# A change to a kernel

A Trainium2 kernel in Tile. Each change is traced through the code before it is run; then its result is given, and at the end why.

## The inputs

From the reference program:

~~~python
D_MODEL = 1024
BATCH = 1
SEQ = 512
DEPTH = 1
PLE_DIM = 256
HEAD_DIM = 64
BRANCH_WIDTH = D_MODEL // 2
N_BRANCHES = 3
NSA_HEADS = BRANCH_WIDTH // HEAD_DIM
NSA_KV_GROUPS = 2
NSA_HPG = NSA_HEADS // NSA_KV_GROUPS
NSA_KV_WIDTH = NSA_KV_GROUPS * HEAD_DIM
NSA_GATE_WIDTH = 3 * NSA_HEADS
CMP_BLOCK = 32
CMP_STRIDE = 16
CMP_HIDDEN = 2 * HEAD_DIM
SEL_BLOCK = 64
SEL_TOPK = 16
WINDOW = 512
Q_BLOCK = 128
SG_GROUPS = 8
SG_CHUNK = 128
RWKV_HEADS = BRANCH_WIDTH // HEAD_DIM
DECAY_LORA = 64
AAA_LORA = 64
RK_SHIFT_WIDTH = 3 * BRANCH_WIDTH + DECAY_LORA + AAA_LORA
IN_SIZES = (BRANCH_WIDTH, 6 * NSA_KV_WIDTH, NSA_GATE_WIDTH, BRANCH_WIDTH,
            BRANCH_WIDTH, BRANCH_WIDTH, BRANCH_WIDTH,
            RK_SHIFT_WIDTH, BRANCH_WIDTH, N_BRANCHES * D_MODEL)
N_IN = 7 * BRANCH_WIDTH + 6 * NSA_KV_WIDTH + NSA_GATE_WIDTH + RK_SHIFT_WIDTH + N_BRANCHES * D_MODEL
NORM_EPS = 1e-6
LN_EPS = 1e-5
GN_EPS = 64e-5
MASK_NEG = -1e30
FORCE_BONUS = 1e4
~~~

The reference program's inputs, by name, type and shape:

~~~text
x: float32 [1, 512, 1024]
p: float32 [1, 1, 512, 256]
norm_g: float32 [1, 1024]
w_in: float32 [1, 1024, 9112]
cmp_w1: float32 [1, 2, 32, 64, 128]
cmp_w2: float32 [1, 2, 128, 64]
cmp_pe: float32 [1, 2, 32, 64]
sg_ln_g: float32 [1, 512]
sg_ln_b: float32 [1, 512]
sg_w: float32 [1, 8, 128, 128]
sg_b: float32 [1, 8, 128]
rk_mu: float32 [1, 1664]
rk_w0: float32 [1, 512]
rk_w2: float32 [1, 64, 512]
rk_a0: float32 [1, 512]
rk_a2: float32 [1, 64, 512]
rk_kk: float32 [1, 8, 64]
rk_ka: float32 [1, 8, 64]
rk_rk: float32 [1, 8, 64]
rk_lnx_g: float32 [1, 512]
rk_lnx_b: float32 [1, 512]
w_branch: float32 [1, 3, 512, 1024]
w_o: float32 [1, 1024, 1024]
ple_norm_g: float32 [1, 1024]
w_ple_gate: float32 [1, 1024, 1024]
w_ple_proj: float32 [1, 256, 1024]
final_norm_g: float32 [1024]
~~~

## The kernel

This version passes the check below.

~~~python
import math
from contextlib import ExitStack
import concourse.bass as bass
import concourse.tile as tile
from concourse import mybir
from concourse.masks import make_identity
from concourse._compat import with_exitstack
F32 = mybir.dt.float32
R = mybir.dt.float32r
BF = mybir.dt.bfloat16
AF = mybir.ActivationFunctionType
OP = mybir.AluOpType
AX = mybir.AxisListType
PSUM = bass.MemoryType.PSUM
NEG = -1e30
WE, NR, NH, NL = 1024,2,3,3
C0 = math.exp(-0.5)
O_NQ, O_NKC, O_NVC, O_NKS, O_NVS, O_NKW, O_NVW = 0, 512, 640, 768, 896, 1024, 1152
O_NZ, O_SU, O_SV, O_SZ, O_RS, O_RZ, O_MG = 1304, 1816, 2328, 2840, 3352, 5016, 5528
def f(ap):
    return ap.bitcast(F32)
@with_exitstack
def hybrid_kernel(ctx, tc, x, p, norm_g, w_in, cmp_w1, cmp_w2, cmp_pe, sg_ln_g, sg_ln_b, sg_w, sg_b,
                  rk_mu, rk_w0, rk_w2, rk_a0, rk_a2, rk_kk, rk_ka, rk_rk, rk_lnx_g, rk_lnx_b,
                  w_branch, w_o, ple_norm_g, w_ple_gate, w_ple_proj, final_norm_g, out, dbg=None):
    nc = tc.nc
    V, S, G, PE, SY = nc.vector, nc.scalar, nc.gpsimd, nc.tensor, nc.sync
    x, p, w_in = x[0], p[0, 0], w_in[0]
    w_branch, w_o, w_pg, w_pp = w_branch[0], w_o[0], w_ple_gate[0], w_ple_proj[0]
    out = out[0]
    def dump(name, ap):
        if dbg is not None and name in dbg:
            SY.dma_start(dbg[name], ap)
    const = ctx.enter_context(tc.tile_pool(name="const", bufs=1))
    wp = ctx.enter_context(tc.tile_pool(name="wp", bufs=2))
    kp_ctx = ExitStack()
    keep = kp_ctx.enter_context(tc.tile_pool(name="keep", bufs=1))
    pmm = ctx.enter_context(tc.tile_pool(name="pmm", bufs=2, space=PSUM))
    def mm(o, a, b, start, stop, **kw):
        PE.matmul(o, a, b, start=start, stop=stop, **kw)
    ph_ = {"l": V}
    def wload(segs, nk):
        n = sum(s[2] for s in segs)
        m = nk * n
        raw = wp.tile([128, WE], F32, tag="wr", name="wr", bufs=NR)
        h = wp.tile([128, WE], R, tag="wh", name="wh", bufs=NH)
        l = wp.tile([128, WE], R, tag="wl", name="wl", bufs=NL)
        v = raw[:, :m].rearrange("p (k n) -> p k n", n=n)
        o = 0
        for w, c0, cn, k0 in segs:
            SY.dma_start(v[:, :, o:o + cn], w.rearrange("(k p) c -> p k c", p=128)[:, k0:k0 + nk, c0:c0 + cn])
            o += cn
        S.copy(h[:, :m], raw[:, :m])
        ph_["l"].tensor_tensor(l[:, :m], raw[:, :m], f(h[:, :m]), OP.subtract)
        return (h[:, :m].rearrange("p (k n) -> p k n", n=n), l[:, :m].rearrange("p (k n) -> p k n", n=n))
    def wparts(segs, nk):
        per = WE // sum(s[2] for s in segs)
        hs, ls = [], []
        for k0 in range(0, nk, per):
            kn = min(per, nk - k0)
            h, l = wload([(w, c0, cn, k0) for w, c0, cn in segs], kn)
            for k in range(kn):
                hs.append(h[:, k, :])
                ls.append(l[:, k, :])
        return hs, ls
    ident = const.tile([128, 128], F32, name="ident")
    make_identity(nc, ident)
    identb = const.tile([128, 128], BF, name="identb")
    V.tensor_copy(identb, ident)
    trib = const.tile([128, 128], BF, name="trib")
    G.memset(trib, 0.0)
    G.affine_select(out=trib, in_=trib, pattern=[[-1, 128]], compare_op=OP.is_ge, fill=NEG, base=0,
                    channel_multiplier=1)
    cmask = const.tile([128, 4, 32], F32, name="cmask")
    G.memset(cmask, 0.0)
    G.affine_select(out=cmask, in_=cmask, pattern=[[128, 4], [-16, 32]], compare_op=OP.is_ge, fill=NEG,
                    base=-31, channel_multiplier=1)
    rowm = const.tile([128, 1], F32, name="rowm")
    G.memset(rowm, 1.0)
    G.affine_select(out=rowm, in_=rowm, pattern=[[0, 1]], compare_op=OP.is_ge, fill=0.0, base=-31,
                    channel_multiplier=1)
    gmask = const.tile([128, 2, 64], F32, name="gmask")
    G.memset(gmask, 1.0)
    for r in (0, 64):
        for ar in range(2):
            G.affine_select(out=gmask[r:r + 64, ar, :], in_=gmask[r:r + 64, ar, :], pattern=[[1, 64]],
                            compare_op=OP.is_ge, fill=0.0, base=ar - 1, channel_multiplier=-1)
    smask = const.tile([128, 8, 64], F32, name="smask")
    G.memset(smask, 1.0)
    G.memset(smask[:, :, 0:1], 0.0)
    tri = const.tile([128, 128], F32, name="tri")
    G.memset(tri, 1.0)
    G.affine_select(out=tri, in_=tri, pattern=[[1, 128]], compare_op=OP.is_ge, fill=0.0, base=0,
                    channel_multiplier=-1)
    mhalf = const.tile([128, 32], F32, name="mhalf")
    G.memset(mhalf, -0.5)
    bones = const.tile([128, 128], F32, name="bones")
    G.memset(bones, 0.0)
    G.memset(bones[0:64, 0:64], 1.0)
    G.memset(bones[64:128, 64:128], 1.0)
    hind = const.tile([128, 4, 8], F32, name="hind")
    G.memset(hind, 0.0)
    for q in range(4):
        for e in range(2):
            G.memset(hind[e * 64:e * 64 + 64, q, 2 * q + e:2 * q + e + 1], 1.0)
    prow = const.tile([128, 128], F32, name="prow")
    G.memset(prow, 0.0)
    pcol = {}
    row = 0
    pls = []
    for nm, src in (("norm_g", norm_g), ("mu", rk_mu), ("w0", rk_w0), ("a0", rk_a0),
                    ("kk", rk_kk.rearrange("o h j -> o (h j)")), ("ka", rk_ka.rearrange("o h j -> o (h j)")),
                    ("rk", rk_rk.rearrange("o h j -> o (h j)")), ("lnx_g", rk_lnx_g), ("lnx_b", rk_lnx_b),
                    ("ple_g", ple_norm_g), ("sg_b", sg_b.rearrange("o g t -> o (g t)"))):
        n = src.shape[1] // 128
        pls.append((prow[row:row + n, :], src[0].rearrange("(a b) -> a b", b=128)))
        pcol[nm] = row
        row += n
    pcol["pe"] = row
    for kv in range(2):
        for lh in range(2):
            pls.append((prow[row + kv * 16:row + kv * 16 + 16, lh * 64:lh * 64 + 64],
                        cmp_pe[0, kv, lh * 16:lh * 16 + 16, :]))
    row += 32
    assert row <= 128
    def load_params():
        for o, i in pls:
            S.dma_start(o, i)
    par = const.tile([128, 128], F32, name="par")
    def pc(nm, i=0, n=1):
        return par[:, pcol[nm] + i:pcol[nm] + i + n]
    hp_ctx = ExitStack()
    hp = hp_ctx.enter_context(tc.tile_pool(name="hp", bufs=1, side="right"))
    hH = hp.tile([128, 8, 512], R, name="hH")
    hL = hp.tile([128, 8, 512], R, name="hL")
    def fm_block(c0, n, evac, w=None, srcH=None, srcL=None, nk=8, pool=None):
        hs, ls = wparts([(w_in if w is None else w, c0, n)], nk)
        sH, sL = (hH, hL) if srcH is None else (srcH, srcL)
        ps = pmm.tile([128, 512], F32, tag="mm", name="mm_ps")
        for k in range(nk):
            mm(ps[:n], hs[k], sH[:, k, :], k == 0, False)
            mm(ps[:n], hs[k], sL[:, k, :], False, False)
            mm(ps[:n], ls[k], sH[:, k, :], False, k == nk - 1)
        evac(ps)
    def tm_chunk(segs, srcH, srcL, nk, evac):
        n = sum(s[2] for s in segs)
        hs, ls = wparts(segs, nk)
        for t in range(4):
            ts = slice(t * 128, (t + 1) * 128)
            ps = pmm.tile([128, 512], F32, tag="mm", name="mm_ps")
            for k in range(nk):
                mm(ps[:, :n], srcH[:, k, ts], hs[k], k == 0, False)
                mm(ps[:, :n], srcH[:, k, ts], ls[k], False, False)
                mm(ps[:, :n], srcL[:, k, ts], hs[k], False, k == nk - 1)
            evac(t, ps)
    xp_ctx = ExitStack()
    xp = xp_ctx.enter_context(tc.tile_pool(name="xp", bufs=1))
    xps = xp_ctx.enter_context(tc.tile_pool(name="xps", bufs=2, space=PSUM))
    pt = xp.tile([128, 4, 256], F32, name="pt")
    SY.dma_start(pt, p.rearrange("(t q) d -> q t d", q=128))
    xs_ = xp.tile([128, 4, 1024], F32, name="xs_")
    ssx = xp.tile([128, 4], F32, name="ssx")
    rsx = xp.tile([128, 4], F32, name="rsx")
    for t in range(4):
        S.dma_start(xs_[:, t, :], x[t * 128:(t + 1) * 128, :])
    load_params()
    dr = {}
    for nm, w in (("su", 512), ("sv", 512), ("sz", 512), ("pp", 1024)):
        dr[nm] = tc.dram_tile([512, w], F32, name="dr_" + nm)
    pH = xp.tile([128, 2, 512], R, name="pH")
    pL = xp.tile([128, 2, 512], R, name="pL")
    for k in range(2):
        ps = xps.tile([128, 512], F32, tag="xt", name="pt_ps")
        for t in range(4):
            PE.transpose(ps[:, t * 128:(t + 1) * 128], pt[:, t, k * 128:(k + 1) * 128], ident)
        S.copy(pH[:, k, :], ps)
        V.tensor_tensor(pL[:, k, :], ps, f(pH[:, k, :]), OP.subtract)
    for cc in range(2):
        def ev_p(t, ps, cc=cc):
            st = xp.tile([128, 512], F32, tag="pst", name="pst", bufs=3)
            S.copy(st, ps)
            SY.dma_start(dr["pp"][t * 128:(t + 1) * 128, cc * 512:cc * 512 + 512], st)
        tm_chunk([(w_pp, cc * 512, 512)], pH, pL, 2, ev_p)
    pp_ps = xps.tile([128, 128], F32, tag="xt", name="par_ps")
    PE.transpose(pp_ps, prow, ident)
    V.tensor_copy(par, pp_ps)
    for t in range(4):
        ts = slice(t * 128, (t + 1) * 128)
        sqj = xp.tile([128, 1024], F32, tag="sqj", name="sqj", bufs=2)
        S.activation(sqj, xs_[:, t, :], AF.Square, accum_out=ssx[:, t:t + 1])
        V.tensor_scalar(rsx[:, t:t + 1], ssx[:, t:t + 1], 1.0 / 1024, 1e-6, op0=OP.mult, op1=OP.add)
        G.tensor_tensor(rsx[:, t:t + 1], rsx[:, t:t + 1], mhalf[:, 0:1], OP.pow)
        V.tensor_scalar(xs_[:, t, :], xs_[:, t, :], rsx[:, t:t + 1], None, op0=OP.mult)
        for a in range(2):
            ks = slice(4 * a, 4 * a + 4)
            ps = xps.tile([128, 4, 128], F32, tag="xt", name="xt_ps")
            for k in range(4):
                PE.transpose(ps[:, k, :], xs_[:, t, (4 * a + k) * 128:(4 * a + k + 1) * 128], ident)
            tg = xp.tile([128, 4, 128], F32, tag="tg", name="tg", bufs=2)
            V.tensor_tensor(tg, ps, pc("norm_g", 4 * a, 4).unsqueeze(2).to_broadcast([128, 4, 128]), OP.mult)
            S.copy(hH[:, ks, ts], tg)
            V.tensor_tensor(hL[:, ks, ts], tg, f(hH[:, ks, ts]), OP.subtract)
    xp_ctx.close()
    hw = const.tile([128, 3, 4], F32, name="hw")
    V.tensor_scalar(hw[:, 0, :], pc("w0", 0, 4), 0.5, None, op0=OP.mult)
    V.tensor_scalar(hw[:, 1, :], pc("a0", 0, 4), 0.5, None, op0=OP.mult)
    V.tensor_scalar(hw[:, 2, :], pc("ka", 0, 4), 0.5, None, op0=OP.mult)
    kam = const.tile([128, 4], F32, name="kam")
    V.tensor_scalar(kam, hw[:, 2, :], -1.0, 1.0, op0=OP.mult, op1=OP.add)
    nsaY = keep.tile([128, 4, 512], F32, name="nsaY")
    AR = keep.tile([128, 2, 4, 512], F32, name="AR")
    kt_, rt = AR[:, 0], AR[:, 1]
    vt = keep.tile([128, 4, 512], F32, name="vt")
    wla = keep.tile([128, 512], F32, name="wla")
    nsa_ctx = ExitStack()
    nsa = nsa_ctx.enter_context(tc.tile_pool(name="nsa", bufs=1))
    qst = nsa.tile([128, 4, 2, 512], R, name="qst")
    kst = [nsa.tile([128, 2, 2, 512], R, name=f"kst{b}") for b in range(2)]
    vst = nsa.tile([128, 4, 2, 2, 128], R, name="vst")
    kcst = nsa.tile([128, 2, 64], R, name="kcst")
    vcst = nsa.tile([32, 2, 128], R, name="vcst")
    gate = nsa.tile([128, 4, 24], F32, name="gate")
    cp_ctx = ExitStack()
    cpp = cp_ctx.enter_context(tc.tile_pool(name="cpp", bufs=1))
    cps = cp_ctx.enter_context(tc.tile_pool(name="cps", bufs=1, space=PSUM))
    kc2 = cpp.tile([128, 2, 2, 512], F32, name="kc2")
    def ev_v(t, ps):
        pv = ps[:, 0:256].rearrange("p (b g d) -> p b g d", b=2, g=2)
        S.copy(vst[:, t, :, :, 0:64], pv)
        V.tensor_tensor(vst[:, t, :, :, 64:128], pv, f(vst[:, t, :, :, 0:64]), OP.subtract)
        S.activation(gate[:, t, :], ps[:, 256:280], AF.Tanh, scale=0.5)
        V.tensor_scalar(gate[:, t, :], gate[:, t, :], 0.5, 0.5, op0=OP.mult, op1=OP.add)
    tm_chunk([(w_in, O_NVS, 128), (w_in, O_NVW, 152)], hH, hL, 8, ev_v)
    ph_["l"] = G
    for q in range(4):
        def ev_q(ps, q=q):
            S.activation(qst[0:64, q, 0, :], ps[0:64], AF.Copy, scale=0.125)
            S.activation(qst[64:128, q, 1, :], ps[64:128], AF.Copy, scale=0.125)
            V.scalar_tensor_tensor(qst[64:128, q, 0, :], ps[0:64], 0.125, f(qst[0:64, q, 0, :]),
                                   op0=OP.mult, op1=OP.subtract)
            V.scalar_tensor_tensor(qst[0:64, q, 1, :], ps[64:128], 0.125, f(qst[64:128, q, 1, :]),
                                   op0=OP.mult, op1=OP.subtract)
        fm_block(O_NQ + 128 * q, 128, ev_q)
    G.memset(kc2[64:128, :, :, 496:512], 0.0)
    for kv in range(2):
        def ev_c(ps, kv=kv):
            for g in range(2):
                S.copy(kc2[0:64, kv, g, :], ps[g * 64:g * 64 + 64, :])
                S.copy(kc2[64:128, kv, g, 0:496], ps[g * 64:g * 64 + 64, 16:512])
        fm_block(O_NKC + 128 * kv, 128, ev_c)
    for b in range(2):
        def ev_k(ps, b=b):
            K = kst[b]
            for g in range(2):
                a, o = (slice(0, 64), slice(64, 128)) if g == 0 else (slice(64, 128), slice(0, 64))
                S.copy(K[a, g, 0, :], ps[a])
                S.copy(K[o, g, 0, :], ps[a])
                V.tensor_tensor(K[a, g, 1, :], ps[a], f(K[a, g, 0, :]), OP.subtract)
                V.tensor_tensor(K[o, g, 1, :], ps[a], f(K[a, g, 0, :]), OP.subtract)
        fm_block((O_NKS, O_NKW)[b], 128, ev_k)
    w2t = cpp.tile([128, 2, 128], F32, name="w2t")
    for kv in range(2):
        for d in range(2):
            SY.dma_start(w2t[:, kv, d * 64:d * 64 + 64], cmp_w2[0, kv])
    for kv in range(2):
        w1t = cpp.tile([128, 16, 128], F32, tag="w1t", name="w1t")
        for lh in range(2):
            SY.dma_start(w1t[lh * 64:lh * 64 + 64], cmp_w1[0, kv, lh * 16:lh * 16 + 16].rearrange("l d h -> d l h"))
        blk = cpp.tile([128, 16, 64], F32, tag="blk", name="blk")
        src = kc2[:, kv].rearrange("p g (n l) -> p l (g n)", l=16)
        V.tensor_tensor(blk, src, pc("pe", kv * 16, 16).unsqueeze(2).to_broadcast([128, 16, 64]), OP.add)
        hid = cps.tile([128, 64], F32, tag="hid", name="hid")
        for l in range(16):
            mm(hid, w1t[:, l, :], blk[:, l, :], l == 0, l == 15)
        th = cpp.tile([128, 64], F32, tag="th", name="th")
        S.activation(th, hid, AF.Tanh, scale=0.5)
        sl = cpp.tile([128, 64], F32, tag="sl", name="sl")
        V.scalar_tensor_tensor(sl, th, 1.0, hid, op0=OP.add, op1=OP.mult)
        if kv == 0:
            pk = cps.tile([128, 64], F32, tag="pk", name="pk")
            mm(pk, w2t[:, 0, :], sl, True, True)
            S.activation(kcst[:, 0, :], pk, AF.Copy, scale=0.5)
            V.scalar_tensor_tensor(kcst[:, 1, :], pk, 0.5, f(kcst[:, 0, :]), op0=OP.mult, op1=OP.subtract)
        else:
            for g in range(2):
                pk = cps.tile([32, 64], F32, tag="pk", name="pk")
                mm(pk, sl[:, g * 32:g * 32 + 32], w2t[:, 1, 0:64], True, True)
                S.activation(vcst[:, g, 0:64], pk, AF.Copy, scale=0.5)
                V.scalar_tensor_tensor(vcst[:, g, 64:128], pk, 0.5, f(vcst[:, g, 0:64]),
                                       op0=OP.mult, op1=OP.subtract)
    cp_ctx.close()
    at_ctx = ExitStack()
    ap_ = at_ctx.enter_context(tc.tile_pool(name="att", bufs=2))
    aps = at_ctx.enter_context(tc.tile_pool(name="aps", bufs=1, space=PSUM))
    for i in range(4):
        isl = slice(i * 128, (i + 1) * 128)
        W = (i + 1) * 128
        sc = aps.tile([128, 8, 32], F32, tag="pt", name="sc_c", bufs=2)
        for h in range(8):
            g = h // 4
            mm(sc[:, h, :], qst[:, h // 2, h % 2, isl], kcst[:, 0, g * 32:g * 32 + 32], True, False)
            mm(sc[:, h, :], qst[:, h // 2, h % 2, isl], kcst[:, 1, g * 32:g * 32 + 32], False, True)
        pcm = ap_.tile([128, 8, 32], F32, tag="pcm", name="pcm")
        mx8 = ap_.tile([128, 8], F32, tag="mx8", name="mx8")
        sm8 = ap_.tile([128, 8], F32, tag="sm8", name="sm8")
        V.tensor_tensor(pcm, sc, cmask[:, i:i + 1, :].to_broadcast([128, 8, 32]), OP.add)
        V.tensor_reduce(mx8, pcm, axis=AX.X, op=OP.max)
        V.tensor_tensor(pcm, pcm, mx8.unsqueeze(2).to_broadcast([128, 8, 32]), OP.subtract)
        S.activation(pcm, pcm, AF.Exp)
        V.tensor_reduce(sm8, pcm, axis=AX.X, op=OP.add)
        V.reciprocal(sm8, sm8)
        gv = gate[:, i, :].rearrange("p (h b) -> p b h", b=3)
        if i == 0:
            V.scalar_tensor_tensor(sm8, sm8, rowm, gv[:, 0, :], op0=OP.mult, op1=OP.mult)
        else:
            V.tensor_tensor(sm8, sm8, gv[:, 0, :], OP.mult)
        V.tensor_tensor(pcm, pcm, sm8.unsqueeze(2).to_broadcast([128, 8, 32]), OP.mult)
        for g in range(2):
            o_ps = aps.tile([128, 512], F32, tag="o", name="o_ps", bufs=2)
            first = True
            for b in range(2):
                P = ap_.tile([128, 4, 512], F32, tag="P", name="P")
                mx = ap_.tile([128, 4], F32, tag="mx", name="mx")
                sm = ap_.tile([128, 4], F32, tag="sm", name="sm")
                for hh in range(4):
                    h = g * 4 + hh
                    s_ps = aps.tile([128, 512], F32, tag="s", name="s_ps", bufs=2)
                    qs = qst[:, h // 2, h % 2, isl]
                    mm(s_ps[:, :W], qs, kst[b][:, g, 0, :W], True, False)
                    mm(s_ps[:, :W], qs, kst[b][:, g, 1, :W], False, False)
                    mm(s_ps[:, i * 128:W], identb, trib, False, True)
                    V.tensor_reduce(mx[:, hh:hh + 1], s_ps[:, :W], axis=AX.X, op=OP.max, negate=True)
                    S.activation(P[:, hh, :W], s_ps[:, :W], AF.Exp, bias=mx[:, hh:hh + 1],
                                 accum_out=sm[:, hh:hh + 1])
                V.reciprocal(sm, sm)
                V.tensor_tensor(sm, sm, gv[:, 1 + b, g * 4:g * 4 + 4], OP.mult)
                for hh in range(4):
                    V.tensor_scalar(P[:, hh, :W], P[:, hh, :W], sm[:, hh:hh + 1], None, op0=OP.mult)
                for kt in range(i + 1):
                    p_ps = aps.tile([128, 512], F32, tag="pt", name="p_ps", bufs=2)
                    for hh in range(4):
                        PE.transpose(p_ps[:, hh * 128:hh * 128 + 128], P[:, hh, kt * 128:kt * 128 + 128], ident)
                    ph = ap_.tile([128, 512], R, tag="ph", name="ph", bufs=3)
                    pl = ap_.tile([128, 512], R, tag="pl", name="pl", bufs=3)
                    S.copy(ph, p_ps)
                    V.tensor_tensor(pl, p_ps, f(ph), OP.subtract)
                    mm(o_ps, vst[:, kt, b, g, :], ph, first, False)
                    first = False
                    mm(o_ps[0:64], vst[:, kt, b, g, 0:64], pl, False, False)
            p_ps = aps.tile([128, 512], F32, tag="pt", name="p_ps", bufs=2)
            for hh in range(4):
                PE.transpose(p_ps[0:32, hh * 128:hh * 128 + 128], pcm[:, g * 4 + hh, :], ident)
            ph = ap_.tile([128, 512], R, tag="ph", name="ph", bufs=3)
            pl = ap_.tile([128, 512], R, tag="pl", name="pl", bufs=3)
            S.copy(ph[0:32], p_ps[0:32])
            V.tensor_tensor(pl[0:32], p_ps[0:32], f(ph[0:32]), OP.subtract)
            mm(o_ps[0:64], vcst[:, g, 0:64], pl[0:32], False, False)
            mm(o_ps, vcst[:, g, :], ph[0:32], False, True)
            ot = ap_.tile([64, 512], F32, tag="ot", name="ot")
            S.copy(ot, o_ps[64:128])
            o4 = o_ps.rearrange("p (a e t) -> p a e t", a=2, e=2)
            t4 = ot.rearrange("p (a e t) -> p a e t", a=2, e=2)
            for e in range(2):
                V.tensor_tensor(nsaY[e * 64:e * 64 + 64, 2 * g:2 * g + 2, isl], o4[0:64, :, e, :], t4[:, :, e, :],
                                OP.add)
    at_ctx.close()
    nsa_ctx.close()
    dump("nsaY", nsaY)
    sh_ctx = ExitStack()
    shp = sh_ctx.enter_context(tc.tile_pool(name="shp", bufs=1, side="right"))
    Sb = [shp.tile([128, 513], F32, name=f"Sb{i}") for i in range(2)]
    for i in range(2):
        G.memset(Sb[i][:, 0:1], 0.0)
    for b in range(13):
        def ev_s(ps, b=b):
            sb = Sb[b % 2]
            S.copy(sb[:, 1:513], ps)
            d = shp.tile([128, 512], F32, tag="d", name="d", bufs=2)
            G.tensor_tensor(d, sb[:, 0:512], sb[:, 1:513], OP.subtract)
            o = (rt, kt_, vt)[b // 4][:, b % 4, :] if b < 12 else wla
            V.scalar_tensor_tensor(o, d, pc("mu", b), sb[:, 1:513], op0=OP.mult, op1=OP.add)
        fm_block(O_RS + 128 * b, 128, ev_s)
    sh_ctx.close()
    dump("rt", rt)
    dump("kt", kt_)
    dump("vt", vt)
    st_ctx = ExitStack()
    stp = st_ctx.enter_context(tc.tile_pool(name="stp", bufs=2))
    rk_ctx = ExitStack()
    rp = rk_ctx.enter_context(tc.tile_pool(name="rp", bufs=1))
    rps = rk_ctx.enter_context(tc.tile_pool(name="rps", bufs=1, space=PSUM))
    Gt = rp.tile([128, 2, 4, 8, 2, 64], F32, name="Gt")
    SV = rp.tile([128, 8, 2, 4, 64], F32, name="SV")
    BKt = rp.tile([128, 8, 4, 2, 64], F32, name="BKt")
    Dt = rp.tile([128, 4, 8], F32, name="Dt")
    G.memset(SV[0:64, 0, 0], 0.0)
    G.memset(SV[64:128, 0, 1], 0.0)
    pr_ctx = ExitStack()
    pr = pr_ctx.enter_context(tc.tile_pool(name="pr", bufs=1))
    w2s = pr.tile([128, 512], F32, name="w2s")
    SY.dma_start(w2s[0:64], rk_w2[0])
    SY.dma_start(w2s[64:128], rk_a2[0])
    S.activation(wla[0:64], wla[0:64], AF.Tanh)
    for t in range(4):
        ps = rps.tile([128, 4, 128], F32, tag="g", name="v_ps", bufs=2)
        for q in range(4):
            PE.transpose(ps[:, q, :], vt[:, q, t * 128:(t + 1) * 128], ident)
        for u in range(2):
            c = 2 * t + u
            S.copy(SV[64:128, c, 0], ps[u * 64:u * 64 + 64, :, 0:64])
            S.copy(SV[0:64, c, 1], ps[u * 64:u * 64 + 64, :, 64:128])
    ss_ps = rps.tile([128, 4, 8], F32, tag="g", name="ss_ps", bufs=2)
    sqs = []
    for q in range(4):
        sq = pr.tile([128, 512], F32, tag=("sig", "cum", "E2", "ta")[q], name="sq")
        S.activation(sq, kt_[:, q, :], AF.Square, scale=pc("kk", q))
        sqs.append(sq)
    for t in range(4):
        for q in range(4):
            mm(ss_ps[:, t, :], sqs[q][:, t * 128:(t + 1) * 128], hind[:, q, :], q == 0, q == 3)
    rin = pr.tile([128, 4, 8], F32, name="rin")
    V.tensor_scalar(rin, ss_ps, 1e-24, None, op0=OP.max)
    G.tensor_tensor(rin, rin, mhalf.rearrange("p (a b) -> p a b", b=8), OP.pow)
    hi = pr.tile([40, 4, 128], R, name="hi")
    rT = pr.tile([40, 512], R, name="rT")
    V.memset(f(hi), 0.0)
    V.memset(f(rT), 0.0)
    hi_ps = rps.tile([8, 4, 128], F32, tag="g", name="hi_ps", bufs=2)
    for q in range(4):
        PE.transpose(hi_ps[:, q, :], hind[:, q, :], ident)
    S.copy(hi[0:8], hi_ps)
    S.copy(hi[32:40], hi_ps)
    rT_ps = rps.tile([8, 512], F32, tag="g", name="rT_ps", bufs=2)
    for t in range(4):
        PE.transpose(rT_ps[:, t * 128:(t + 1) * 128], rin[:, t, :], ident)
    S.copy(rT[0:8], rT_ps)
    V.tensor_tensor(rT[32:40], rT_ps, f(rT[0:8]), OP.subtract)
    for q in range(4):
        def tl(nm, shape=(128, 512), bufs=1):
            return pr.tile(list(shape), F32, tag=nm, name=nm, bufs=bufs)
        zw = rps.tile([128, 512], F32, tag="g", name="zw", bufs=2)
        mm(zw, w2s[0:64, q * 128:(q + 1) * 128], wla[0:64], True, True)
        sig = tl("sig")
        S.activation(sig, zw, AF.Tanh, scale=0.5, bias=hw[:, 0, q:q + 1])
        V.tensor_scalar(sig, sig, 0.5, 0.5, op0=OP.mult, op1=OP.add)
        cum = tl("cum")
        V.tensor_tensor_scan(cum, smask.rearrange("p a b -> p (a b)"), sig, 0.0, op0=OP.mult, op1=OP.add)
        E1 = tl("E1", (128, 8, 65))
        G.memset(E1[:, :, 0:1], 1.0)
        cumv = cum.rearrange("p (c t) -> p c t", t=64)
        S.activation(E1[:, :, 1:65], cumv, AF.Exp, scale=-C0)
        E2 = tl("E2")
        S.activation(E2, cum, AF.Exp, scale=C0)
        G.tensor_copy(Dt[:, q, :], E1[:, :, 64])
        za = rps.tile([128, 512], F32, tag="g", name="za", bufs=2)
        mm(za, w2s[64:128, q * 128:(q + 1) * 128], wla[64:128], True, True)
        ta = tl("ta")
        S.activation(ta, za, AF.Tanh, scale=0.5, bias=hw[:, 1, q:q + 1])
        m1 = tl("m1")
        V.tensor_scalar(m1, ta, hw[:, 2, q:q + 1], kam[:, q:q + 1], op0=OP.mult, op1=OP.add)
        V.tensor_scalar(ta, ta, 0.5, 0.5, op0=OP.mult, op1=OP.add)
        ri = rps.tile([128, 512], F32, tag="g", name="ri", bufs=2)
        mm(ri, hi[:, q, :], rT, True, True)
        kkn = tl("kkn")
        V.scalar_tensor_tensor(kkn, kt_[:, q, :], pc("kk", q), ri, op0=OP.mult, op1=OP.mult)
        V.tensor_tensor(m1, kt_[:, q, :], m1, OP.mult)
        v3 = lambda a: a.rearrange("p (c t) -> p c t", t=64)
        V.scalar_tensor_tensor(v3(kt_[:, q, :]), v3(kkn), -1.0, E1[:, :, 0:64], op0=OP.mult, op1=OP.mult)
        G.tensor_tensor(kkn, kkn, ta, OP.mult)
        bk = pr.tile([128, 8, 3, 64], F32, tag="bk", name="bk")
        V.tensor_tensor(bk[:, :, 1, :], v3(m1), v3(E2), OP.mult)
        V.tensor_tensor(bk[:, :, 0, :], v3(kkn), v3(E2), OP.mult)
        S.copy(bk[64:128, :, 2, :], bk[64:128, :, 0, :])
        G.tensor_tensor(m1, rt[:, q, :], m1, OP.mult)
        V.tensor_tensor(v3(rt[:, q, :]), v3(rt[:, q, :]), E1[:, :, 1:65], OP.mult)
        bor = pr.tile([128, 128], F32, tag="bor", name="bor")
        V.tensor_scalar(bor, bones, pc("rk", q), None, op0=OP.mult)
        bo = rps.tile([128, 512], F32, tag="g", name="bo", bufs=2)
        mm(bo, bor, m1, True, True)
        V.tensor_tensor(vt[:, q, :], bo, vt[:, q, :], OP.mult)
        for e in range(2):
            r0 = e * 64
            for c0 in (0, 4):
                ps = rps.tile([128, 4, 2, 64], F32, tag="g", name="g_ps", bufs=2)
                for c in range(c0, c0 + 4):
                    cs = slice(c * 64, c * 64 + 64)
                    st = bk[r0:r0 + 64, c, e:e + 2, :].rearrange("p s t -> p (s t)")
                    mm(ps[:, c - c0], st, AR[r0:r0 + 64, :, q, cs], True, True)
                V.tensor_tensor(Gt[:, e, q, c0:c0 + 4], ps,
                                gmask.unsqueeze(1).to_broadcast([128, 4, 2, 64]), OP.mult)
        bkp = bk[:, :, 0:2, :]
        V.tensor_tensor(bkp, bkp, E1[:, :, 64:65].unsqueeze(3).to_broadcast([128, 8, 2, 64]), OP.mult)
        for c0 in (0, 4):
            ps = rps.tile([128, 4, 128], F32, tag="g", name="bk_ps", bufs=2)
            for c in range(c0, c0 + 4):
                PE.transpose(ps[:, c - c0, :], bkp[:, c].rearrange("p s t -> p (s t)"), ident)
            S.copy(BKt[:, c0:c0 + 4, q, 0, :], ps[:, :, 0:64])
            S.copy(BKt[0:64, c0:c0 + 4, q, 1, :], ps[64:128, :, 64:128])
            S.copy(BKt[64:128, c0:c0 + 4, q, 1, :], ps[0:64, :, 64:128])
    pr_ctx.close()
    dump("Gt", Gt)
    dump("BKt", BKt)
    ch_ctx = ExitStack()
    iv = ch_ctx.enter_context(tc.tile_pool(name="iv", bufs=1))
    Ml = iv.tile([128, 32, 32], F32, name="Ml")
    Xl = iv.tile([128, 32, 32], F32, name="Xl")
    tmp = iv.tile([128, 1024], F32, name="itmp")
    X11 = tmp.rearrange("p (a b) -> p a b", b=32)
    Tt = Ml
    XT = iv.tile([128, 32, 64], F32, name="XT")
    G.memset(XT, 0.0)
    def pview(Q):
        e, blk = Q // 2, Q % 2
        return Gt[32 * Q:32 * Q + 32, e, :, :, 0, 32 * blk:32 * blk + 32].rearrange("p q c t -> p t (q c)")
    for Q in range(4):
        V.transpose(Ml[32 * Q:32 * Q + 32], pview(Q))
    G.memset(Xl, 0.0)
    G.memset(Xl.rearrange("p a b -> p (a b)")[:, 0:1024:33], 1.0)
    for s in range(31):
        n, j = 31 - s, s + 1
        tv = tmp[:, :n * j].rearrange("p (a b) -> p a b", b=j)
        V.tensor_tensor(tv, Ml[:, s + 1:32, s:s + 1].to_broadcast([128, n, j]),
                        Xl[:, s:s + 1, 0:j].to_broadcast([128, n, j]), OP.mult)
        V.tensor_tensor(Xl[:, s + 1:32, 0:j], Xl[:, s + 1:32, 0:j], tv, OP.add)
    for Q in range(4):
        blk = Q % 2
        rs = slice(32 * Q, 32 * Q + 32)
        V.transpose(XT[rs, :, 32 * blk:32 * blk + 32].rearrange("p a t -> p t a"), Xl[rs])
        if blk == 0:
            V.transpose(X11[rs].rearrange("p a t -> p t a"), Xl[rs].rearrange("p t s -> p s t"))
    iv_ps = [rps.tile([128, 16, 32], F32, tag=f"y{a}", name="iv_ps") for a in range(2)]
    for e in range(2):
        a = slice(e * 64, e * 64 + 32)
        o = slice(e * 64 + 32, e * 64 + 64)
        for m in range(32):
            mm(iv_ps[m // 16][o, m % 16, :], Gt[a, e, m // 8, m % 8, 0, 32:64], X11[a, m, :], True, True)
        for w in range(2):
            (S.copy if e else V.tensor_copy)(Tt[o, 16 * w:16 * w + 16, :], iv_ps[w][o])
    for e in range(2):
        a = slice(e * 64, e * 64 + 32)
        o = slice(e * 64 + 32, e * 64 + 64)
        for m in range(32):
            mm(iv_ps[m // 16][a, m % 16, :], Tt[o, m, :], XT[o, m, 32:64], True, True)
        for w in range(2):
            (S.copy if e else V.tensor_copy)(XT[a, 16 * w:16 * w + 16, 32:64], iv_ps[w][a])
    for e in range(2):
        rs = slice(e * 64, e * 64 + 64)
        S.copy(Gt[rs, e, :, :, 0, :], kt_[rs].rearrange("p q (c t) -> p q c t", t=64))
    dump("XT", XT)
    own = [slice(0, 64), slice(64, 128)]
    for c in range(8):
        cs = slice(c * 64, c * 64 + 64)
        u = c % 2
        ur = slice(u * 64, u * 64 + 64)
        if u == 0:
            Yp = [rps.tile([128, 4, 64], F32, tag=f"y{e}", name="Yp") for e in range(2)]
        r_ps = rps.tile([128, 4, 64], F32, tag="ch", name="r_ps", bufs=2)
        for q in range(4):
            for e in range(2):
                mm(r_ps[own[e], q, :], Gt[:, e, q, c, 0, :], SV[:, c, e, q, :], True, True)
        for q in range(4):
            for e in range(2):
                mm(Yp[e][ur, q, :], rt[own[e], q, cs], SV[own[e], c, e, q, :], q == 0, False,
                   skip_group_check=True)
        if c < 7:
            ds = iv.tile([128, 4, 64], F32, tag="ds", name="ds", bufs=2)
            for e in range(2):
                G.tensor_tensor(ds[own[e]], SV[own[e], c, e],
                                Dt[own[e], :, c:c + 1].to_broadcast([64, 4, 64]), OP.mult)
        r_sb = iv.tile([128, 4, 64], F32, tag="r_sb", name="r_sb", bufs=2)
        S.copy(r_sb, r_ps)
        u_ps = rps.tile([128, 4, 64], F32, tag="ch", name="u_ps", bufs=2)
        for q in range(4):
            for e in range(2):
                mm(u_ps[own[e], q, :], XT[own[e], q * 8 + c, :], r_sb[own[e], q, :], True, True)
        V.tensor_copy(SV[own[0], c, 0], u_ps[own[0]])
        S.copy(SV[own[1], c, 1], u_ps[own[1]])
        if c < 7:
            s_ps = rps.tile([128, 4, 64], F32, tag="ch", name="st_ps", bufs=2)
            for q in range(4):
                for e in range(2):
                    mm(s_ps[own[e], q, :], BKt[:, c, q, e, :], SV[:, c, e, q, :], True, True)
            for e in range(2):
                V.tensor_tensor(SV[own[e], c + 1, e], ds[own[e]], s_ps[own[e]], OP.add)
        for q in range(4):
            for e in range(2):
                mm(Yp[e][ur, q, :], Gt[:, e, q, c, 1, :], SV[:, c, e, q, :], False, q == 3,
                   skip_group_check=True)
        if u == 1:
            t = c // 2
            ts = slice(t * 128, (t + 1) * 128)
            mu = iv.tile([128, 4, 2], F32, tag="mu", name="mu", bufs=2)
            yc = iv.tile([128, 4, 2, 64], F32, tag="yc", name="yc", bufs=2)
            for e in range(2):
                V.tensor_reduce(mu[:, :, e], Yp[e], axis=AX.X, op=OP.add)
            V.tensor_scalar(mu, mu, 1.0 / 64, None, op0=OP.mult)
            for e in range(2):
                V.tensor_tensor(yc[:, :, e, :], Yp[e], mu[:, :, e].unsqueeze(2).to_broadcast([128, 4, 64]),
                                OP.subtract)
            ysq = iv.tile([128, 4, 2, 64], F32, tag="ysq", name="ysq", bufs=1)
            S.activation(ysq, yc, AF.Square)
            va = iv.tile([128, 4, 2], F32, tag="va", name="va", bufs=2)
            V.tensor_reduce(va, ysq, axis=AX.X, op=OP.add)
            V.tensor_scalar(va, va, 1.0 / 64, 64e-5, op0=OP.mult, op1=OP.add)
            G.tensor_tensor(va, va, mhalf[:, 0:8].rearrange("p (a b) -> p a b", b=2), OP.pow)
            V.tensor_tensor(yc, yc, va.unsqueeze(3).to_broadcast([128, 4, 2, 64]), OP.mult)
            ps = rps.tile([128, 4, 128], F32, tag="g", name="yt_ps", bufs=2)
            for q in range(4):
                PE.transpose(ps[:, q, :], yc[:, q].rearrange("p e i -> p (e i)"), ident)
            for q in range(4):
                V.scalar_tensor_tensor(vt[:, q, ts], ps[:, q, :], pc("lnx_g", q), vt[:, q, ts],
                                       op0=OP.mult, op1=OP.add)
    ch_ctx.close()
    rk_ctx.close()
    dump("vt2", vt)
    for nm, off in (("su", O_SU), ("sv", O_SV), ("sz", O_SZ)):
        for hf in range(2):
            def ev_t(t, ps, nm=nm, hf=hf):
                st = stp.tile([128, 512], F32, tag="st", name="st")
                S.copy(st[:, 0:256], ps[:, 0:256])
                SY.dma_start(dr[nm][t * 128:(t + 1) * 128, hf * 256:hf * 256 + 256], st[:, 0:256])
            tm_chunk([(w_in, off + 256 * hf, 256)], hH, hL, 8, ev_t)
    for q in range(4):
        def ev_z(ps, q=q):
            st = stp.tile([128, 512], F32, tag="st", name="st")
            S.activation(st, ps, AF.Tanh, scale=0.5)
            V.scalar_tensor_tensor(st, st, 1.0, ps, op0=OP.add, op1=OP.mult)
            G.tensor_tensor(nsaY[:, q, :], nsaY[:, q, :], st, OP.mult)
        fm_block(O_NZ + 128 * q, 128, ev_z)
    st_ctx.close()
    ph_["l"] = V
    yp_ctx = ExitStack()
    yp = yp_ctx.enter_context(tc.tile_pool(name="yp", bufs=2, side="right"))
    mg_ctx = ExitStack()
    gp = mg_ctx.enter_context(tc.tile_pool(name="gp", bufs=2, side="right"))
    gps = mg_ctx.enter_context(tc.tile_pool(name="gps", bufs=2, space=PSUM))
    macc = gp.tile([128, 8, 512], F32, name="macc", bufs=1)
    def ytiles():
        return (yp.tile([128, 4, 512], R, tag="ysH", name="ysH"), yp.tile([128, 4, 512], R, tag="ysL", name="ysL"))
    def merge(b, yH, yL, fin):
        for m in range(8):
            sg = gp.tile([128, 512], F32, tag="sg", name="sg")
            fm_block(O_MG + b * 1024 + m * 128, 128, lambda ps: S.activation(sg, ps, AF.Sigmoid))
            hs, ls = wparts([(w_branch[b], m * 128, 128)], 4)
            ps = gps.tile([128, 512], F32, tag="br", name="br_ps")
            for k in range(4):
                mm(ps, hs[k], yH[:, k, :], k == 0, False)
                mm(ps, hs[k], yL[:, k, :], False, False)
                mm(ps, ls[k], yH[:, k, :], False, k == 3)
            if b == 0:
                V.tensor_tensor(macc[:, m, :], sg, ps, OP.mult)
            else:
                V.tensor_tensor(sg, sg, ps, OP.mult)
                G.tensor_tensor(macc[:, m, :], macc[:, m, :], sg, OP.add)
            fin(m)
    y0H, y0L = ytiles()
    for q in range(4):
        S.activation(y0H[:, q, :], nsaY[:, q, :], AF.Copy, scale=0.5)
        V.scalar_tensor_tensor(y0L[:, q, :], nsaY[:, q, :], 0.5, f(y0H[:, q, :]), op0=OP.mult, op1=OP.subtract)
    sg_ctx = ExitStack()
    sp = sg_ctx.enter_context(tc.tile_pool(name="sp", bufs=2))
    sps = sg_ctx.enter_context(tc.tile_pool(name="sps", bufs=2, space=PSUM))
    lng = sp.tile([128, 512], F32, tag="lng", name="lng", bufs=1)
    lnb = sp.tile([128, 512], F32, tag="lnb", name="lnb", bufs=1)
    SY.dma_start(lng, sg_ln_g.to_broadcast([128, 512]))
    SY.dma_start(lnb, sg_ln_b.to_broadcast([128, 512]))
    wsr = sp.tile([128, 8, 128], F32, tag="wsr", name="wsr", bufs=1)
    SY.dma_start(wsr, sg_w[0].rearrange("g t s -> t g s"))
    wsT = sp.tile([128, 8, 128], F32, tag="wsT", name="wsT", bufs=1)
    for a in range(2):
        ps = sps.tile([128, 4, 128], F32, tag="ps", name="ws_ps")
        for g in range(4):
            PE.transpose(ps[:, g, :], wsr[:, 4 * a + g, :], ident)
        V.tensor_tensor(wsT[:, 4 * a:4 * a + 4, :], ps, tri.unsqueeze(1).to_broadcast([128, 4, 128]), OP.mult)
    vn = sp.tile([128, 4, 512], F32, tag="vn", name="vn", bufs=1)
    us = sp.tile([128, 4, 512], F32, tag="us", name="us", bufs=1)
    mv = sp.tile([128, 4, 2], F32, tag="mv", name="mv", bufs=1)
    for t in range(4):
        rows = slice(t * 128, (t + 1) * 128)
        SY.dma_start(us[:, t, :], dr["su"][rows, :])
        SY.dma_start(vn[:, t, :], dr["sv"][rows, :])
        bs = sp.tile([128, 6], F32, tag="bs", name="bs")
        V.bn_stats(bs, vn[:, t, :])
        V.bn_aggr(mv[:, t, :], bs)
    rs4 = sp.tile([128, 4], F32, tag="rs4", name="rs4", bufs=1)
    V.tensor_scalar(rs4, mv[:, :, 1], 1e-5, None, op0=OP.add)
    G.tensor_tensor(rs4, rs4, mhalf[:, 0:4], OP.pow)
    for t in range(4):
        V.tensor_scalar(vn[:, t, :], vn[:, t, :], mv[:, t, 0:1], rs4[:, t:t + 1], op0=OP.subtract, op1=OP.mult)
        G.tensor_tensor(vn[:, t, :], vn[:, t, :], lng, OP.mult)
        V.tensor_tensor(vn[:, t, :], vn[:, t, :], lnb, OP.add)
    y1H, y1L = ytiles()
    for g in range(8):
        ps = sps.tile([128, 4, 64], F32, tag="ps", name="mx_ps")
        mm(ps, wsT[:, g, :], vn[:, :, g * 64:g * 64 + 64], True, True)
        V.scalar_tensor_tensor(us[:, :, g * 64:g * 64 + 64], ps, pc("sg_b", g), us[:, :, g * 64:g * 64 + 64],
                               op0=OP.add, op1=OP.mult)
    for t in range(4):
        rows = slice(t * 128, (t + 1) * 128)
        z = sp.tile([128, 512], F32, tag="z", name="z")
        SY.dma_start(z, dr["sz"][rows, :])
        zs = sp.tile([128, 512], F32, tag="zs", name="zs")
        S.activation(zs, z, AF.Sigmoid)
        G.tensor_tensor(zs, zs, z, OP.mult)
        V.tensor_tensor(us[:, t, :], us[:, t, :], zs, OP.mult)
    for q in range(4):
        ps = sps.tile([128, 512], F32, tag="ps", name="ut_ps")
        for t in range(4):
            PE.transpose(ps[:, t * 128:(t + 1) * 128], us[:, t, q * 128:(q + 1) * 128], ident)
        S.copy(y1H[:, q, :], ps)
        V.tensor_tensor(y1L[:, q, :], ps, f(y1H[:, q, :]), OP.subtract)
    sg_ctx.close()
    merge(0, y0H, y0L, lambda m: None)
    y2H, y2L = ytiles()
    for q in range(4):
        def ev_r(ps, q=q):
            zs = gp.tile([128, 512], F32, tag="sg", name="zs")
            S.activation(zs, ps, AF.Sigmoid)
            V.tensor_tensor(zs, zs, ps, OP.mult)
            V.scalar_tensor_tensor(vt[:, q, :], vt[:, q, :], pc("lnx_b", q), zs, op0=OP.add, op1=OP.mult)
            S.copy(y2H[:, q, :], vt[:, q, :])
            V.tensor_tensor(y2L[:, q, :], vt[:, q, :], f(y2H[:, q, :]), OP.subtract)
        fm_block(O_RZ + 128 * q, 128, ev_r)
    merge(1, y1H, y1L, lambda m: None)
    kp_ctx.close()
    mp = ctx.enter_context(tc.tile_pool(name="mp", bufs=1))
    mH = mp.tile([128, 8, 512], R, name="mH")
    mL = mp.tile([128, 8, 512], R, name="mL")
    ep = ctx.enter_context(tc.tile_pool(name="ep", bufs=1))
    x1 = ep.tile([128, 4, 1024], F32, name="x1")
    pp = ep.tile([128, 4, 1024], F32, name="pp")
    fg = ep.tile([128, 1024], F32, name="fg")
    for t in range(4):
        S.dma_start(x1[:, t, :], x[t * 128:(t + 1) * 128, :])
        S.dma_start(pp[:, t, :], dr["pp"][t * 128:(t + 1) * 128, :])
    S.dma_start(fg, final_norm_g.unsqueeze(0).to_broadcast([128, 1024]))
    def fin(m):
        S.copy(mH[:, m, :], macc[:, m, :])
        V.tensor_tensor(mL[:, m, :], macc[:, m, :], f(mH[:, m, :]), OP.subtract)
    merge(2, y2H, y2L, fin)
    mg_ctx.close()
    yp_ctx.close()
    hp_ctx.close()
    eps = ctx.enter_context(tc.tile_pool(name="eps", bufs=2, space=PSUM))
    e2 = ctx.enter_context(tc.tile_pool(name="e2", bufs=1, side="right"))
    for cc in range(4):
        def ev_o(t, ps, cc=cc):
            V.tensor_tensor(x1[:, t, cc * 256:cc * 256 + 256], ps[:, 0:256], x1[:, t, cc * 256:cc * 256 + 256],
                            OP.add)
        tm_chunk([(w_o, cc * 256, 256)], mH, mL, 8, ev_o)
    hT2 = e2.tile([128, 8, 512], R, name="hT2")
    lT2 = e2.tile([128, 8, 512], R, name="lT2")
    s1 = e2.tile([128, 4], F32, name="s1")
    s2 = e2.tile([128, 4, 4], F32, name="s2")
    s3 = e2.tile([128, 4], F32, name="s3")
    for t in range(4):
        ts = slice(t * 128, (t + 1) * 128)
        sqj = e2.tile([128, 1024], F32, tag="sqj", name="sqj")
        S.activation(sqj, x1[:, t, :], AF.Square, accum_out=s1[:, t:t + 1])
        V.tensor_scalar(s1[:, t:t + 1], s1[:, t:t + 1], 1.0 / 1024, 1e-6, op0=OP.mult, op1=OP.add)
        G.tensor_tensor(s1[:, t:t + 1], s1[:, t:t + 1], mhalf[:, 0:1], OP.pow)
        for a in range(2):
            ps = eps.tile([128, 4, 128], F32, tag="tp", name="x1_ps")
            for k in range(4):
                PE.transpose(ps[:, k, :], x1[:, t, (4 * a + k) * 128:(4 * a + k + 1) * 128], ident)
            tg = e2.tile([128, 4, 128], F32, tag="tg", name="tg", bufs=2)
            V.tensor_tensor(tg, ps, pc("ple_g", 4 * a, 4).unsqueeze(2).to_broadcast([128, 4, 128]), OP.mult)
            S.copy(hT2[:, 4 * a:4 * a + 4, ts], tg)
            V.tensor_tensor(lT2[:, 4 * a:4 * a + 4, ts], tg, f(hT2[:, 4 * a:4 * a + 4, ts]), OP.subtract)
    for cc in range(4):
        cs = slice(cc * 256, cc * 256 + 256)
        def ev_g(t, ps, cc=cc, cs=cs):
            gt = e2.tile([128, 256], F32, tag="gt", name="gt", bufs=2)
            S.activation(gt, ps[:, 0:256], AF.Sigmoid, scale=s1[:, t:t + 1])
            V.tensor_tensor(gt, gt, pp[:, t, cs], OP.mult)
            V.tensor_tensor(x1[:, t, cs], x1[:, t, cs], gt, OP.add)
            sq = e2.tile([128, 256], F32, tag="sq", name="sq", bufs=2)
            S.activation(sq, x1[:, t, cs], AF.Square, accum_out=s2[:, t, cc:cc + 1])
            if cc == 3:
                V.tensor_reduce(s3[:, t:t + 1], s2[:, t, :], axis=AX.X, op=OP.add)
                V.tensor_scalar(s3[:, t:t + 1], s3[:, t:t + 1], 1.0 / 1024, 1e-6, op0=OP.mult, op1=OP.add)
                G.tensor_tensor(s3[:, t:t + 1], s3[:, t:t + 1], mhalf[:, 0:1], OP.pow)
                V.scalar_tensor_tensor(x1[:, t, :], x1[:, t, :], s3[:, t:t + 1], fg, op0=OP.mult, op1=OP.mult)
                SY.dma_start(out[t * 128:(t + 1) * 128, :], x1[:, t, :])
        tm_chunk([(w_pg, cc * 256, 256)], hT2, lT2, 8, ev_g)
_INS = ['x', 'p', 'norm_g', 'w_in', 'cmp_w1', 'cmp_w2', 'cmp_pe', 'sg_ln_g', 'sg_ln_b', 'sg_w', 'sg_b',
        'rk_mu', 'rk_w0', 'rk_w2', 'rk_a0', 'rk_a2', 'rk_kk', 'rk_ka', 'rk_rk', 'rk_lnx_g', 'rk_lnx_b',
        'w_branch', 'w_o', 'ple_norm_g', 'w_ple_gate', 'w_ple_proj', 'final_norm_g']
_OUT_SHAPE = (1, 512, 1024)
def kernel(**inputs):
    import numpy as np
    import concourse.bacc as bacc
    from concourse.bass_utils import run_bass_kernel_spmd
    nc = bacc.Bacc("TRN2", target_bir_lowering=False, num_devices=1)
    arrays, args = {}, []
    for name in _INS:
        a = np.ascontiguousarray(inputs[name])
        arrays[f"in_{name}_dram"] = a
        args.append(nc.dram_tensor(f"in_{name}_dram", a.shape, mybir.dt.from_np(a.dtype),
                                   kind="ExternalInput").ap())
    args.append(nc.dram_tensor("out_0_dram", _OUT_SHAPE, F32, kind="ExternalOutput").ap())
    with tile.TileContext(nc) as tc:
        hybrid_kernel(tc, *args)
    r = run_bass_kernel_spmd(nc, [arrays], core_ids=[0])
    return r.results[0]["out_0_dram"]
~~~

## The check

Each version is built for the chip and then run in the instruction-level simulator with its race detector on. The run must end, and the outputs must be finite and agree with the reference within bounds. A version can fail by a data race, a semaphore race, a deadlock, NaN or inf, wrong values, a read of memory that it has not written, or a refusal by the build. The simulator fills memory that was never written with NaN and refuses most reads of bytes that still belong to an earlier tile. Tile gives a tile its slot at its first write; tiles of one tag take their slots in the order in which the code first writes them, while other ready work may be reordered; a deadlock over slots is found when the kernel is built.

## Change 1, to the kernel above

~~~diff
--- before.py
+++ after.py
@@ -13,7 +13,7 @@
 AX = mybir.AxisListType
 PSUM = bass.MemoryType.PSUM
 NEG = -1e30
-WE, NR, NH, NL = 1024,2,3,3
+WE, NR, NH, NL = 560,4,5,5
 C0 = math.exp(-0.5)
 O_NQ, O_NKC, O_NVC, O_NKS, O_NVS, O_NKW, O_NVW = 0, 512, 640, 768, 896, 1024, 1152
 O_NZ, O_SU, O_SV, O_SZ, O_RS, O_RZ, O_MG = 1304, 1816, 2328, 2840, 3352, 5016, 5528
~~~

### Trace

1. There is one hunk, one line. `WE, NR, NH, NL` go from 1024,2,3,3 to 560,4,5,5. `WE` sets the free width of tags `wr`, `wh` and `wl` in pool `wp`, and `per = WE // sum(...)` in `wparts`. `NR`, `NH` and `NL` set the slot counts of those tags. No PSUM tile, no hand-written semaphore and no engine choice changes.

2. Does any load overrun the narrower tile? `m = nk * n` with `kn = min(per, nk - k0)`, so m ≤ per·n ≤ 560 whenever n ≤ 560. The widths used are:
   - n=512 (`w_pp`): per=1, m=512.
   - n=280 (`O_NVS` 128 plus `O_NVW` 152): per=560//280=2, m=560, which fills the tile exactly.
   - n=256 (su/sv/sz, `w_o`, `w_pg`): per=2, m=512.
   - n=128 (`fm_block`, `w_branch`): per=4, m=512.

   No per is zero, so `range(0, nk, per)` is legal, and `raw[:, :m]` never passes column 560.

3. Does the smaller `per` keep more tiles live than there are slots? `wparts` returns views of every `h` and `l` of a block, and in `tm_chunk` each of t=0..3 reads every `hs[k]` with only two `pmm` slots, so the loads of one `tm_chunk` block must not exceed 5.
   - n=512, nk=2: k0=0,1, two loads.
   - n=280, nk=8: k0=0,2,4,6, four loads (formerly per=3, three loads in exactly three slots).
   - n=256, nk=8: four loads.
   - n=128, nk=8: k0=0,4, two loads.
   - `w_branch`, nk=4: one load.

   The largest is four, against NH=NL=5. Three slots would have stuck here, but the slot counts rise on the same line. This closes.

4. Do blocks overlap into a cycle? Take two successive 256-wide blocks. Block A writes `wh` slots 0–3. B's first load takes slot 4, and its second needs slot 0, released after A's last matmul that reads it. `tm_chunk` reads every `hs[k]` in each of t=0..3, so that release waits for A's t=3 group. That group needs a `pmm` slot (two), freed by A's evacuations of t=0 and t=1, and none of those reads a B tile. The dependency runs only backwards in code order. In `merge`, `fm_block` takes two loads and `wparts(w_branch)` one; the first two are finished by the sigmoid's matmuls, and even all three fit in five.

5. Can `raw` cause a cycle? `wr` has four slots, and each is released after `S.copy(h[:, :m], raw[:, :m])` and the subtract. B's four raws may load early, while B's second copy waits for slot 0 of `wh`. A's evacuation DMA also sits on SY (`SY.dma_start(dr[nm]...)`), with `st` in two slots. It depends on A's matmuls and, through the two `st` slots, on earlier stores. B's raw loads 1–4 need only A's raws, all consumed before A's matmuls start. A fifth raw belongs to block C and waits on B's first subtract, which needs only the free fifth `wh`/`wl` slots. No edge from A to a later block appears.

6. Are all bytes that are read also written? For n=280 two DMAs fill `v[:, :, 0:128]` and `v[:, :, 128:280]` for each k. The copy and subtract cover `[:, :m]` with m=kn·n, exactly the bytes loaded. The tail beyond m (48 columns when m=512) is never read. Slot reuse is ordered by Tile's dependencies on each tile.

7. Are the source slices right? `w.rearrange("(k p) c -> p k c", p=128)[:, k0:k0 + nk, c0:c0 + cn]`, where `nk` inside `wload` is kn. For n=280 the last trip is k0=6, rows 768–1023, and k=0,1 are appended as entries 6 and 7. For `w_pp`, k0=1 gives rows 128–255. `hs` has nk entries in k order, so each matmul gets the same operand and the start/stop flags are unchanged. The arithmetic order is unchanged.

8. Are the operands still legal? `hs[k]` begins at k·n·4 bytes: 0 or 1120 for n=280, element-aligned as the Trainium skill's SBUF page asks. Matmul output widths stay at most 512. A DMA moves at most a few runs per partition, far below the 65,535-descriptor limit on the DMA page. Space: before, 1024·4·(2+3+3)=32768 bytes; after, 560·4·14=31360. The pool shrinks by 1408 bytes, and later tiles move by a multiple of 128 bytes.

9. The weighing: the riskiest new access is the four-load block (n=280 or 256), where all four `wh` and `wl` tiles stay live until the last t. `NH, NL = 5,5` closes it with one slot spare, and 2·280=560 fits the tile exactly. No fault remains; the forecast is that the version passes with the same values.

Verdict before the run: it passes the check (chance of passing: 95 in 100).

### Result

The version passed the check.

## Why change 1 passed

A near version deadlocked:

~~~text
DeadlockException: Deadlock detected!
Tile wh_446 (needed by I-450, InstTensorCopy from kernel.py::53) is waiting for a slot of tag 'wh' (without tag= or offset=, a tile's tag is its name) of pool 'wp' (bufs=6); all of that tag's slots are held by wh_404, wh_411, wh_418, wh_425, wh_432, wh_439.
Tile wr_616 (needed by I-619, InstDMACopy from kernel.py::51) is waiting for a slot of tag 'wr' (without tag= or offset=, a tile's tag is its name) of pool 'wp' (bufs=4); all of that tag's slots are held by wr_445, wr_452, wr_575, wr_581.
[cut]
~~~

From that version to this one:

~~~diff
--- before.py
+++ after.py
@@ -14,5 +14,5 @@
 PSUM = bass.MemoryType.PSUM
 NEG = -1e30
-WE, NR, NH, NL = 512,4,6,6
+WE, NR, NH, NL = 560,4,5,5
 C0 = math.exp(-0.5)
 O_NQ, O_NKC, O_NVC, O_NKS, O_NVS, O_NKW, O_NVW = 0, 512, 640, 768, 896, 1024, 1152
~~~

The block that could most easily have broken is `tm_chunk([(w_in, O_NVS, 128), (w_in, O_NVW, 152)], hH, hL, 8, ev_v)`, whose width is 128+152=280. `wparts` traces every load of a block before `tm_chunk` traces a matmul, and the t=3 matmuls still read every `hs[k]`. So, with only two `pmm` slots, the loads of one `tm_chunk` block must fit the slots of `wh` and `wl`. That rule comes from the code together with Tile's slot release, and the near version's message confirms it.

With `WE` 560, `per = WE // sum(s[2] for s in segs)` gives 2. Eight k tiles then make four loads, against five slots, and 2·280=560 fills the tile exactly. Every other width also needs at most four.

In the near version 512//280=1, so the same block makes eight loads against six slots. The message fits: six `wh` tiles, `wh_404` to `wh_439`, are held, and `wh_446` has no slot. `wr_445` and `wr_452`, likely raws seven and eight, wait on their copies, while `wr_575` and `wr_581` are likely a later block's. The number that saves this version is `WE`, 48 columns wider, since its slot count is lower, five instead of six. Behaviour on a chip: not run.

The trace in hindsight. Step 3 decided it: four loads for n=280 against five slots, with the former 1024//280=3 giving three loads in three slots. The near version's run bears out that count by failing at eight loads against six. One step has false words. Step 5 says A's raws are "all consumed before A's matmuls start". The first matmul of t=0 reads only `hs[0]` and can start after the first copy, while later raws are still unread. The true ground is that the copy and subtract of A's raws do not depend on A's matmuls once four slots are free. The pass settles steps 4 and 5's doubt about a cycle between blocks for this build, and step 8's space question. Step 3's remark that three slots would have stuck is not run.

To carry over. When a change shrinks a weight tile's width, recompute the integer division for every block width and compare the loads that one block keeps live with the slot count of its tag; a small width change can halve or double the loads.
